# A change to a kernel

A Trainium2 kernel in Tile. Each change is traced through the code before it is run; then its result is given, and at the end why.

## The inputs

From the reference program:

~~~python
D_MODEL = 2048
BATCH = 1
SEQ = 256
DEPTH = 2
W_CONV = D_MODEL // 2
HEAD_DIM = 64
N_Q_HEADS = (D_MODEL // 2) // HEAD_DIM
N_KV_HEADS = N_Q_HEADS // 4
GQA_GROUP = N_Q_HEADS // N_KV_HEADS
W_ATT = N_Q_HEADS * HEAD_DIM
W_KV = N_KV_HEADS * HEAD_DIM
W_MIX = W_CONV + W_ATT
IN_SPLITS = [W_CONV, W_CONV, W_CONV, W_ATT, W_KV, W_KV, W_ATT]
W_IN = sum(IN_SPLITS)
CONV_WIDTH = 31
CONV_PAD = CONV_WIDTH // 2
WINDOW = 128
BLK = 128
NUM_BUCKETS = 32
MAX_DISTANCE = 128
PLE_DIM = 256
EPS = 1e-6
NEG = -1e30
N_MIXERS = 2
BLOCK = 128
NEG_INF = -1e30
RMS_EPS = 1e-6
FOX_HEAD_DIM = 64
FOX_HEADS = D_MODEL // FOX_HEAD_DIM
FOX_WIDTH = FOX_HEADS * FOX_HEAD_DIM
FOX_IN = 4 * FOX_WIDTH + FOX_HEADS
SWA_HEAD_DIM = 64
SWA_Q_HEADS = D_MODEL // SWA_HEAD_DIM
SWA_KV_HEADS = SWA_Q_HEADS // 8
SWA_GROUP = SWA_Q_HEADS // SWA_KV_HEADS
SWA_WINDOW = 128
SWA_WIDTH = SWA_Q_HEADS * SWA_HEAD_DIM
SWA_KV_WIDTH = SWA_KV_HEADS * SWA_HEAD_DIM
ROPE_THETA = 500000.0
def setup_inputs(seed=0):
    out = dict(first_inputs(seed))
    for name, value in second_inputs(seed + 1).items():
        if name != "x":
            out[name + "_2"] = value
    return out
def setup_inputs(seed=0):
    import zlib
    import numpy as np
    out = dict(_drawn_inputs(seed))
    spreads = {}
    factors = {'norm_g': 5.873,
     'conv_b': 4.519,
     'cln_g': 7.49,
     'cln_b': 8.0,
     'sink': 8.0,
     'pe_g': 4.456,
     'norm_g_2': 6.484,
     'swa_sinks_2': 35.066,
     'final_g_2': 7.501}
    for name, (base, spread) in spreads.items():
        noise = np.random.default_rng([zlib.crc32(name.encode()), seed]).standard_normal(out[name].shape)
        drawn = base * np.exp(spread * noise) if base else spread * noise
        out[name] = __import__('jax').numpy.asarray(drawn.astype(out[name].dtype))
    for name, factor in factors.items():
        out[name] = (out[name] * factor).astype(out[name].dtype)
    return out
~~~

## The kernel

This version passes the check below. Parts that the changes do not touch are left out, as marked.

~~~python
from contextlib import ExitStack
import numpy as np
import concourse.bass as bass
import concourse.tile as tile
from concourse import mybir
from concourse._compat import with_exitstack
from concourse.masks import make_identity
F32 = mybir.dt.float32
F32R = mybir.dt.float32r
AF = mybir.ActivationFunctionType
ALU = mybir.AluOpType
PSUM = bass.MemoryType.PSUM
DRAM = bass.MemoryType.DRAM
P = 128
T = 256
D = 2048
KC = D // P
NP = KC // 2
EPS = 1e-6
NEG = -1e30
TAPS = 31
PAD = TAPS // 2
AW = T + 2 * PAD
ROPE_HALF = 8
ROPE_THETA = 500000.0
CONV_PER_TICK = 4
WAIT_P, WAIT_V = 4, 2
@with_exitstack
def block_kernel(ctx: ExitStack, tc: tile.TileContext, I, out):
    nc = tc.nc
    V, A, G, PE = nc.vector, nc.scalar, nc.gpsimd, nc.tensor
    def pool(name, bufs, **kw):
        return ctx.enter_context(tc.tile_pool(name=name, bufs=bufs, **kw))
    cp = pool("const", 1)
    hp = pool("state", 1)
    opp = pool("operand", 1)
    wp = pool("weights", 1)
    ap_ = pool("attn", 1)
# ... lines 39 to 41 left out
    def work(name, shape=(P, 2, T)):
        return ap_.tile(list(shape), F32, tag=name, bufs=3 if name == "t" else 2, name=name)
    def mm_bank():
        return pp.tile([P, 2, T], F32, tag="mm", bufs=2, name="mm")
    def s_bank():
        return pp.tile([P, 2, T], F32, tag="s", bufs=2, name="s")
    def pt_bank():
        return pp.tile([P, 2, T], F32, tag="pt", bufs=2, name="pt")
    def o_bank():
        return pp.tile([P, 2, T], F32, tag="o", bufs=1, name="o")
    def cv_bank():
        return pp.tile([P, 2, T], F32, tag="cv", bufs=1, name="cv")
    def op_pair():
        hi = opp.tile([P, 2, T], F32R, tag="oh", bufs=12, name="oh")
        lo = opp.tile([P, 2, T], F32R, tag="ol", bufs=12, name="ol")
        return hi, lo
    background = []
    def start(gen, delay=0):
        background.append([delay, gen])
    def tick():
        for item in list(background):
            item[0] -= 1
            while item[0] <= 0:
                try:
                    item[0] = next(item[1])
                except StopIteration:
                    background.remove(item)
                    break
    def drain(gens=None):
        while any(gens is None or item[1] in gens for item in background):
            tick()
    h = [hp.tile([P, 2, T], F32, tag=f"h{j}", name=f"h{j}") for j in range(NP)]
    vec = cp.tile([P, 8, KC], F32, name="vec")
    cvec = cp.tile([P, 3, 2, 8], F32, name="cvec")
    sinkb = cp.tile([P, 2, 16], F32, name="sinkb")
    ssinkb = cp.tile([P, 32], F32, name="ssinkb")
    nsinkb = cp.tile([P, 2, 16], F32, name="nsinkb")
    nssinkb = cp.tile([P, 32], F32, name="nssinkb")
    bf = cp.tile([32, 1], F32, name="bf")
    mask = cp.tile([P, T], F32, name="mask")
    rbx = cp.tile([33, 16], F32, name="rbx")
    selr = cp.tile([P, 32], F32, name="selr")
    sel = cp.tile([P, 32], F32R, name="sel")
    ident = cp.tile([P, P], F32, name="ident")
    ones = cp.tile([P, 2], F32, name="ones")
    onesq = cp.tile([P, P], F32, name="onesq")
    cwh = cp.tile([P, 2, 8, TAPS], F32, name="cwh")
    chalf = cp.tile([P, 3, 2, 8], F32, name="chalf")
    peh = cp.tile([P, 2, KC], F32, name="peh")
    fgn = cp.tile([P, KC], F32, name="fgn")
    bd = dp.tile([16, 512], F32, name="bd")
    bdr = dp.tile([16, P, 512], F32, name="bdr")
    def load_h(js):
        for j in js:
            nc.sync.dma_start(out=h[j], in_=I["x"][:, 2 * j:2 * j + 2, :])
    def load_consts():
        nc.sync.dma_start(out=cvec, in_=I["cvec"])
        cw = work("t", (P, 2, 8, TAPS))
        nc.sync.dma_start(out=cw, in_=I["convw"])
        V.tensor_scalar(out=cwh, in0=cw, scalar1=0.5, scalar2=None, op0=ALU.mult)
        V.tensor_scalar(out=chalf, in0=cvec, scalar1=0.5, scalar2=None, op0=ALU.mult)
    def load_more_consts():
# ... lines 104 to 111 left out
        V.tensor_scalar(out=nsinkb, in0=sinkb, scalar1=-1.0, scalar2=None, op0=ALU.mult)
        V.tensor_scalar(out=nssinkb, in0=ssinkb, scalar1=-1.0, scalar2=None, op0=ALU.mult)
        V.tensor_scalar(out=peh, in0=vec[:, 2:4, :], scalar1=0.5, scalar2=None, op0=ALU.mult)
        V.tensor_tensor(out=fgn, in0=vec[:, 4, :], in1=vec[:, 5, :], op=ALU.mult)
        V.tensor_copy(out=sel, in_=selr)
        yield 2
        ps = o_bank()
        PE.matmul(out=ps[0:16].rearrange("p a t -> p (a t)"), lhsT=rbx, rhs=onehot,
                  start=True, stop=True)
        brow = work("t", (16, 512))
        V.tensor_copy(out=brow, in_=ps[0:16].rearrange("p a t -> p (a t)"))
        nc.sync.dma_start(out=bd, in_=brow)
        for g in range(4):
            yield 5
            nc.sync.dma_start(out=bdr[4 * g:4 * g + 4].rearrange("h p t -> p h t"),
                              in_=bd[None, 4 * g:4 * g + 4, :].broadcast_to([P, 4, 512]))
    def load_bias(g2):
        b = ap_.tile([P, 2, 3 * P], F32, tag="bias", bufs=2, name="bias")
        base = bdr[2 * g2:2 * g2 + 2]
        src = bass.AP(tensor=base.tensor, offset=base.offset + 127,
                      ap=[[511, P], [512 * P, 2], [1, 3 * P]])
        nc.sync.dma_start(out=b, in_=src)
        return b
    count = [0]
    early = {}
    def load_unit(src):
        raw = wp.tile([P, 1024], F32, tag="wraw", bufs=4, name="wraw")
        nc.sync.dma_start(out=raw, in_=src)
        return raw
    def unit(src, pool_every, key=None):
        raw = early.pop(key) if key in early else load_unit(src)
        hi = wp.tile([P, 1024], F32R, tag="whi", bufs=3, name="whi")
        lo = wp.tile([P, 1024], F32R, tag="wlo", bufs=3, name="wlo")
        A.copy(out=hi, in_=raw)
        count[0] += 1
        eng = G if pool_every and count[0] % pool_every == 0 else V
        eng.tensor_tensor(out=lo, in0=raw, in1=hi.bitcast(F32), op=ALU.subtract)
        return hi, lo
    def gemm_half(ps, w, chunk, a, kh, op, pool_every, first, last):
        hi, lo = unit(w[chunk, kh], pool_every, key=(w.tensor.name, w.offset, chunk, kh))
        for k in range(8):
            c = kh * 8 + k
            xh, xl = op[c // 2][0][:, c % 2, :], op[c // 2][1][:, c % 2, :]
            PE.matmul(out=ps[:, a, :], lhsT=hi[:, k * P:(k + 1) * P], rhs=xh,
                      start=(first and k == 0), stop=False)
            PE.matmul(out=ps[:, a, :], lhsT=hi[:, k * P:(k + 1) * P], rhs=xl,
                      start=False, stop=False)
        for k in range(8):
            c = kh * 8 + k
            xh = op[c // 2][0][:, c % 2, :]
            PE.matmul(out=ps[:, a, :], lhsT=lo[:, k * P:(k + 1) * P], rhs=xh,
                      start=False, stop=(last and k == 7))
        tick()
    def gemm_pair(w, pair, op, pool_every, khs=(0, 1)):
        ps = mm_bank()
        for a in range(2):
            for n, kh in enumerate(khs):
                gemm_half(ps, w, 2 * pair + a, a, kh, op, pool_every, n == 0, n == 1)
        return ps
    def gemm_two_pairs(w, pairs, op, pool_every, khs=(0, 1), before_second=None):
        ps = [mm_bank(), mm_bank()]
        order = [(0, 0, 0), (1, 0, 0), (0, 0, 1), (0, 1, 0), (0, 1, 1), (1, 0, 1), (1, 1, 0),
                 (1, 1, 1)]
        for i, (b, a, n) in enumerate(order):
            if n == 1 and before_second is not None:
                before_second()
                before_second = None
            gemm_half(ps[b], w, 2 * pairs[b] + a, a, khs[n], op, pool_every, n == 0, n == 1)
            if i == 4:
                yield ps[0]
        yield ps[1]
    def gemm_all(w, op, pool_every, khs=(0, 1), before_second=None, n=NP):
        yield from gemm_two_pairs(w, (0, 1), op, pool_every, khs, before_second)
        for j in range(2, n):
            yield gemm_pair(w, j, op, pool_every, khs)
    def gemm_tok(w, op, pool_every, second):
        pss = [mm_bank()[:, 0, :], second()[:, 0, :]]
        for u in range(4):
            hi, lo = unit(w[u], pool_every)
            for k in range(4):
                c = 4 * u + k
                for t in range(2):
                    xh = op[c // 2][0][:, c % 2, t * P:(t + 1) * P]
                    xl = op[c // 2][1][:, c % 2, t * P:(t + 1) * P]
                    wh, wl = hi[:, k * T:(k + 1) * T], lo[:, k * T:(k + 1) * T]
                    PE.matmul(out=pss[t], lhsT=xh, rhs=wh, start=(c == 0), stop=False)
                    PE.matmul(out=pss[t], lhsT=xl, rhs=wh, start=False, stop=False)
                    PE.matmul(out=pss[t], lhsT=xh, rhs=wl, start=False, stop=(c == KC - 1))
            tick()
        return pss
    def bc2(t):
        return t[:, None, :].broadcast_to([P, 2, T])
    def times_R(ps, R):
        z = work("z")
        V.tensor_tensor(out=z, in0=ps, in1=bc2(R), op=ALU.mult)
        return z
    def split_into(hi, lo, src, scale=None):
        if scale is None:
            A.copy(out=hi, in_=src)
            V.tensor_tensor(out=lo, in0=src, in1=hi.bitcast(F32), op=ALU.subtract)
        else:
            A.activation(out=hi, in_=src, func=AF.Copy, scale=scale)
            V.scalar_tensor_tensor(out=lo, in0=src, scalar=scale, in1=hi.bitcast(F32),
                                   op0=ALU.mult, op1=ALU.subtract)
    def split(src, scale=None):
        hi, lo = op_pair()
        split_into(hi, lo, src, scale)
        return hi, lo
    def scaled_split(src, gcols, on_dve=False):
        hi, lo = op_pair()
        for a in range(2):
# ... lines 223 to 232 left out
    class SumSq:
        def __init__(self, tag="acc"):
            self.tag, self.acc = tag, None
        def add(self, src, gcols=None):
            first = self.acc is None
            if first:
                self.acc = ap_.tile([P, 2, T], F32, tag=self.tag, bufs=1, name="acc")
                sq = self.acc
            else:
                sq = work("t")
            if gcols is None:
                A.activation(out=sq, in_=src, func=AF.Square)
            else:
                for a in range(2):
                    A.activation(out=sq[:, a, :], in_=src[:, a, :], func=AF.Square,
                                 scale=gcols[:, a:a + 1])
            if not first:
                V.tensor_tensor(out=self.acc, in0=self.acc, in1=sq, op=ALU.add)
        def fold(self):
            V.tensor_tensor(out=self.acc[:, 0, :], in0=self.acc[:, 0, :], in1=self.acc[:, 1, :],
                            op=ALU.add)
        def add_chunk(self, src):
            sq = work("t", (P, T))
            A.activation(out=sq, in_=src, func=AF.Square)
            V.tensor_tensor(out=self.acc[:, 0, :], in0=self.acc[:, 0, :], in1=sq, op=ALU.add)
        def token_sums(self):
            ps = o_bank()
            for t in range(2):
                PE.matmul(out=ps[:, 0, 2 * t:2 * t + 2], lhsT=self.acc[:, 0, t * P:(t + 1) * P],
                          rhs=ones, start=True, stop=True)
            return ps[:, 0, 0:4:2]
    def rsqrt_small(v, n):
        y = sp.tile([P, n], F32, tag="rs_y", bufs=4, name="rs_y")
        iv, iy = v.bitcast(mybir.dt.int32), y.bitcast(mybir.dt.int32)
        V.tensor_scalar(out=iy, in0=iv, scalar1=1, scalar2=None, op0=ALU.arith_shift_right)
        V.tensor_scalar(out=iy, in0=iy, scalar1=-1, scalar2=0x5F3759DF, op0=ALU.mult, op1=ALU.add)
        for _ in range(3):
            t1 = sp.tile([P, n], F32, tag="rs_t", bufs=4, name="rs_t")
            V.tensor_tensor(out=t1, in0=y, in1=y, op=ALU.mult)
            V.scalar_tensor_tensor(out=t1, in0=t1, scalar=-0.5, in1=v, op0=ALU.mult, op1=ALU.mult)
            y2 = sp.tile([P, n], F32, tag="rs_y", bufs=4, name="rs_y")
# ... lines 274 to 276 left out
    def mean_eps(ps, n, extra=None):
        v = sp.tile([P, 2], F32, tag="rs_v", bufs=2, name="rs_v")
        if extra is not None:
            u = sp.tile([P, 2], F32, tag="rs_u", bufs=2, name="rs_u")
            V.tensor_tensor(out=u, in0=ps, in1=extra, op=ALU.mult)
            ps = u
        V.tensor_scalar(out=v, in0=ps, scalar1=1.0 / n, scalar2=EPS, op0=ALU.mult, op1=ALU.add)
        return v
    def rows_psum(col):
        ps = o_bank()
        for t in range(2):
            PE.transpose(out=ps[:, 0, t * P:(t + 1) * P],
                         in_=col[:, t:t + 1].broadcast_to([P, P]), identity=ident)
        return ps[:, 0, :]
    def to_rows(col, R):
        A.copy(out=R, in_=rows_psum(col))
    def row_tile(name):
        return ap_.tile([P, T], F32, tag="R", bufs=4, name=name)
    def norm_gen(ss, n, box, wait=(1, 2)):
        ss.fold()
        yield wait[0]
        box[0] = rsqrt_small(mean_eps(ss.token_sums(), n), 2)
        yield wait[1]
        R = row_tile("R")
        to_rows(box[0], R)
        box[1] = R
    def silu2(ps, R, name):
        z = times_R(ps, R)
        t = work("t")
        A.activation(out=t, in_=z, func=AF.Tanh, scale=0.5)
        g = work(name)
        V.scalar_tensor_tensor(out=g, in0=t, scalar=1.0, in1=z, op0=ALU.add, op1=ALU.mult)
        return g
    vv = ap_.tile([P, 3584], F32R, tag="vv", name="vv")
    vg = vv[:, 0:2560].rearrange("p (k g s d) -> p k g s d", k=2, g=4, s=5)
    vf = vv.rearrange("p (b k c s d) -> p b k c s d", b=2, k=2, c=2, s=7)
    kdh = ap_.tile([P, 2, 4, T], F32R, tag="kdh", name="kdh")
    kdl = ap_.tile([P, 4, T], F32R, tag="kdl", name="kdl")
    def attend_gen(q, k_of, c, mask_of, keys, gate, dst, v_of,
                   sink=None, nsink=None, extra=None, norm_on_act=False):
        sc = [s_bank(), s_bank()]
        for qt in range(2):
            n = keys[qt]
            qs = slice(qt * P, (qt + 1) * P)
            for hh in range(2):
                PE.matmul(out=sc[hh][:, qt, 0:n], lhsT=q[:, 2 * c + hh, qs],
                          rhs=k_of(hh)[0][:, 0:n], start=True, stop=False)
            for hh in range(2):
                r = slice(64 * hh, 64 * hh + 64)
                PE.matmul(out=sc[hh][:, qt, 0:n], lhsT=q[r, 2 * c + hh, qs],
                          rhs=k_of(hh)[1][:, 0:n], start=False, stop=(extra is None))
            if extra is not None:
                for hh in range(2):
                    l, r = extra(hh)
                    PE.matmul(out=sc[hh][:, qt, 0:n], lhsT=l, rhs=r[:, 0:n], start=False, stop=True)
        pr = ap_.tile([P, 2, 2, T], F32, tag="pr", bufs=2, name="pr")
        mx = sp.tile([P, 2, 2], F32, tag="mx", bufs=2, name="mx")
        for hh in range(2):
            for qt in range(2):
                n = keys[qt]
                V.tensor_tensor_reduce(out=pr[:, hh, qt, 0:n], in0=sc[hh][:, qt, 0:n],
                                       in1=mask_of(hh, qt), scale=1.0, scalar=NEG, op0=ALU.add,
                                       op1=ALU.max, accum_out=mx[:, hh, qt:qt + 1])
        negm = sp.tile([P, 2, 2], F32, tag="negm", bufs=2, name="negm")
# ... lines 341 to 346 left out
        sm = sp.tile([P, 2, 2], F32, tag="sm", bufs=2, name="sm")
# ... lines 348 to 352 left out
        if sink is not None:
            es = sp.tile([P, 2, 2], F32, tag="es", bufs=2, name="es")
# ... lines 355 to 358 left out
        rd = sp.tile([P, 2, 2], F32, tag="rd", bufs=2, name="rd")
        V.reciprocal(out=rd, in_=sm)
        for hh in range(2):
            for qt in range(2):
                p, r = pr[:, hh, qt, 0:keys[qt]], rd[:, hh, qt:qt + 1]
                if norm_on_act:
                    A.activation(out=p, in_=p, func=AF.Copy, scale=r)
                else:
                    V.tensor_scalar(out=p, in0=p, scalar1=r, scalar2=None, op0=ALU.mult)
        yield WAIT_P
        pth, ptl = [], []
        for hh in range(2):
            ps = pt_bank()
            for kt in range(2):
                for qt in range(2):
                    if kt * P >= keys[qt]:
                        continue
                    PE.transpose(out=ps[:, kt, qt * P:(qt + 1) * P],
                                 in_=pr[:, hh, qt, kt * P:(kt + 1) * P], identity=ident)
            ph = ap_.tile([P, 2, T], F32R, tag="pth", bufs=2, name="pth")
            pl = ap_.tile([P, 2, T], F32R, tag="ptl", bufs=2, name="ptl")
            psf, phf, plf = (x.rearrange("p a t -> p (a t)") for x in (ps, ph, pl))
            spans = [(0, 512)] if keys[0] == T else [(0, 256), (384, 512)]
            for a, b in spans:
                A.copy(out=phf[:, a:b], in_=psf[:, a:b])
                V.tensor_tensor(out=plf[:, a:b], in0=psf[:, a:b], in1=phf[:, a:b].bitcast(F32),
                                op=ALU.subtract)
            pth.append(ph)
            ptl.append(pl)
        yield WAIT_V
        late = gate[0] is None
        while gate[0] is None:
            yield 1
        if late and c:
            yield 1
        gate_c = gate[0][:, c, :]
        o = o_bank()
        for hh in range(2):
            for kt in range(2):
                q0 = 0 if kt * P < keys[0] else P
                vhl, v0 = v_of(hh, kt)
                PE.matmul(out=o[:, hh, q0:], lhsT=vhl, rhs=pth[hh][:, kt, q0:],
                          start=(kt == 0), stop=False)
                PE.matmul(out=o[:, hh, q0:], lhsT=v0, rhs=ptl[hh][:, kt, q0:], start=False,
                          stop=(kt == 1))
        y = ap_.tile([P, T], F32, tag="y", bufs=2, name="y")
        for hh in range(2):
            r = slice(64 * hh, 64 * hh + 64)
            A.copy(out=y[r], in_=o[64 - 64 * hh:128 - 64 * hh, hh, :])
            V.tensor_tensor(out=y[r], in0=o[r, hh, :], in1=y[r], op=ALU.add)
        V.tensor_tensor(out=y, in0=y, in1=gate_c, op=ALU.mult)
        split_into(dst[0][:, c, :], dst[1][:, c, :], y, 0.5)
    def q_stack(src):
        q = ap_.tile([P, 4, T], F32R, tag="q", bufs=2, name="q")
        for hh in range(2):
            r = slice(64 * hh, 64 * hh + 64)
            o = slice(64 - 64 * hh, 128 - 64 * hh)
            A.activation(out=q[r, hh::2, :], in_=src[r], func=AF.Copy, scale=0.125)
            V.scalar_tensor_tensor(out=q[o, hh::2, :], in0=src[r], scalar=0.125,
                                   in1=q[r, hh::2, :].bitcast(F32), op0=ALU.mult,
                                   op1=ALU.subtract)
        return q
    def zero_v():
        G.memset(vv.bitcast(F32), 0.0)
    def kdup(ks):
        hi, lo = kdh[:, 0], kdl
        for s in range(2):
            r = slice(64 * s, 64 * s + 64)
            o = slice(64 - 64 * s, 128 - 64 * s)
            A.copy(out=hi[r, s::2, :], in_=ks[r])
            V.tensor_tensor(out=lo[r, s::2, :], in0=ks[r], in1=hi[r, s::2, :].bitcast(F32),
                            op=ALU.subtract)
            A.copy(out=hi[o, s::2, :], in_=ks[r])
            V.tensor_copy(out=lo[o, s::2, :], in_=lo[r, s::2, :].bitcast(F32))
    def k_gqa(g):
        return lambda hh: (kdh[:, 0, g, :], kdl[64 * hh:64 * hh + 64, g, :])
    def v_gqa(pss, rcol):
        for t in range(2):
            src = pss[t].rearrange("p (g d) -> p g d", g=4)
            for s in (1, 3):
                A.activation(out=vg[:, t, :, s, :], in_=src, func=AF.Copy, scale=rcol[:, t:t + 1])
            V.scalar_tensor_tensor(out=vg[:, t, :, 2, :], in0=src, scalar=rcol[:, t:t + 1],
                                   in1=vg[:, t, :, 1, :].bitcast(F32), op0=ALU.mult,
                                   op1=ALU.subtract)
    def v_gqa_op(g):
        def v_of(hh, kt):
            v = vg[:, kt, g].rearrange("p s d -> p (s d)")
            return v[:, 64 + 64 * hh:192 + 64 * hh], v[:, 192 - 192 * hh:320 - 192 * hh]
        return v_of
    def v_pair_op(b, c):
        def v_of(hh, kt):
            v = vf[:, b, kt, c].rearrange("p s d -> p (s d)")
            return v[:, 320 * hh:320 * hh + P], v[:, P + 64 * hh:256 + 64 * hh]
        return v_of
    class Next:
        def __init__(self, gcols, second=None):
            self.op, self.ss, self.gcols = [], SumSq("acc"), gcols
            self.second = second
            self.ss2 = SumSq("acc2") if second is not None else None
        def operand(self, j, on_dve=False):
            self.op.append(scaled_split(h[j], self.gcols[:, 2 * j:2 * j + 2], on_dve))
        def squares(self, j):
            self.ss.add(h[j])
            if self.second is not None:
                self.ss2.add(h[j], self.second[:, 2 * j:2 * j + 2])
        def __call__(self, j):
            self.operand(j)
            self.squares(j)
    def layer1(i, cur, nxt, PW=1, PO=3):
        w = I["w_in"][i]
        xop = cur.op
        VAL, GLU, AZ, Q, K, BZ = 0, 4, 8, 12, 16, 17
        apad = hp.tile([P, 8, AW], F32, tag="apad", name="apad")
        G.memset(apad[:, :, 0:PAD], 0.0)
        G.memset(apad[:, :, PAD + T:], 0.0)
        acc = [hp.tile([P, 2, T], F32, tag=f"ca{j}", name="ca") for j in range(4)]
        box = [None, None]
        if i:
            start(norm_gen(cur.ss, D, box))
        conv_ready = [0]
        def conv_gen():
            for j in range(4):
                while conv_ready[0] <= j:
                    yield 1
                cv = cv_bank()
                n = 0
                for tap in range(TAPS):
                    for a in range(2):
                        c = 2 * j + a
                        src = apad[:, c, tap:tap + T]
                        wt = cwh[:, i, c, tap:tap + 1]
                        if tap == 0:
                            V.tensor_scalar(out=cv[:, a, :], in0=src, scalar1=wt,
                                            scalar2=cvec[:, 0, i, c:c + 1], op0=ALU.mult,
                                            op1=ALU.add)
                        else:
                            V.scalar_tensor_tensor(out=cv[:, a, :], in0=src, scalar=wt,
                                                   in1=cv[:, a, :], op0=ALU.mult, op1=ALU.add)
                        n += 1
                        if n % CONV_PER_TICK == 0:
                            yield 1
                A.copy(out=acc[j], in_=cv)
            s = work("t")
            V.tensor_tensor(out=s, in0=acc[0], in1=acc[1], op=ALU.add)
            for j in range(2, 4):
                V.tensor_tensor(out=s, in0=s, in1=acc[j], op=ALU.add)
            yield 3
            ps = o_bank()
            for a in range(2):
                PE.matmul(out=ps[:, 0, :], lhsT=onesq, rhs=s[:, a, :], start=(a == 0),
                          stop=(a == 1))
            mu = row_tile("mu")
            A.activation(out=mu, in_=ps[:, 0, :], func=AF.Copy, scale=1.0 / 1024)
            lss = SumSq("acc2")
            for j in range(4):
                V.tensor_tensor(out=acc[j], in0=acc[j], in1=bc2(mu), op=ALU.subtract)
                lss.add(acc[j])
            lbox = [None, None]
            yield from norm_gen(lss, 1024, lbox, (3, 3))
            for j in range(4):
                V.tensor_tensor(out=acc[j], in0=acc[j], in1=bc2(lbox[1]), op=ALU.mult)
                t = work("t")
                for a in range(2):
                    c = 2 * j + a
                    A.activation(out=t[:, a, :], in_=acc[j][:, a, :], func=AF.Tanh,
                                 scale=chalf[:, 1, i, c:c + 1], bias=chalf[:, 2, i, c:c + 1])
                    V.tensor_scalar(out=acc[j][:, a, :], in0=acc[j][:, a, :],
                                    scalar1=cvec[:, 1, i, c:c + 1], scalar2=cvec[:, 2, i, c:c + 1],
                                    op0=ALU.mult, op1=ALU.add)
                V.scalar_tensor_tensor(out=acc[j], in0=t, scalar=1.0, in1=acc[j], op0=ALU.add,
                                       op1=ALU.mult)
                yield 1
        def conv_in(j, first=False):
            if first:
                pg, pv = None, None
                for ps in gemm_two_pairs(w, (GLU + j, VAL + j), xop, PW,
                                         before_second=lambda: None):
                    if pg is None:
                        pg = ps
                        if box[1] is None and not i:
                            pass
                        z = times_R(pg, box[1])
                        t = work("t")
                        A.activation(out=t, in_=z, func=AF.Tanh, scale=0.5)
                    else:
                        pv = ps
            else:
                pg = gemm_pair(w, GLU + j, xop, PW)
                z = times_R(pg, box[1])
                t = work("t")
                A.activation(out=t, in_=z, func=AF.Tanh, scale=0.5)
                pv = gemm_pair(w, VAL + j, xop, PW)
            z2 = times_R(pv, box[1])
            V.scalar_tensor_tensor(out=apad[:, 2 * j:2 * j + 2, PAD:PAD + T], in0=t, scalar=1.0,
                                   in1=z2, op0=ALU.add, op1=ALU.mult)
            conv_ready[0] = j + 1
        ybs, agens = [], []
        def attend(j):
            bias = [load_bias(2 * j), load_bias(2 * j + 1)]
            q = q_stack(times_R(gemm_pair(w, Q + j, xop, PW), box[1]))
            gate = [None]
            dst = op_pair()
            for c in range(2):
                hd = 4 * j + 2 * c
                b = bias[c]
                g = attend_gen(q, k_gqa(j), c,
                               lambda hh, qt, b=b: b[:, hh, P - P * qt:P - P * qt + T], (T, T),
                               gate, dst, v_gqa_op(j), sink=sinkb[:, i, hd:hd + 2],
                               nsink=nsinkb[:, i, hd:hd + 2], norm_on_act=True)
                start(g, 2 + 2 * c)
                agens.append(g)
            gate[0] = silu2(gemm_pair(w, BZ + j, xop, PW), box[1], "gate")
            ybs.append(dst)
        ea = [None]
        e = [None] * NP
        ess = SumSq("acc2")
        pq = [None]
        def ple_units(us, bank):
            if pq[0] is None:
                z = work("z")
                nc.sync.dma_start(out=z, in_=I["p"][i])
                pq[0] = ap_.tile([P, 4, T], F32R, tag="q", bufs=2, name="pq")
                split_into(pq[0][:, 0:2, :], pq[0][:, 2:4, :], z)
                yield 3
            ph, pl = pq[0][:, 0:2, :], pq[0][:, 2:4, :]
            for u in us:
                hi, lo = unit(I["w_pe"][i, u], PW)
                hi = hi.rearrange("p (k n) -> p k n", k=2)
                lo = lo.rearrange("p (k n) -> p k n", k=2)
                for b in range(2):
                    ps = bank()
                    for a in range(2):
                        cs = slice((2 * b + a) * P, (2 * b + a + 1) * P)
                        for k in range(2):
                            PE.matmul(out=ps[:, a, :], lhsT=hi[:, k, cs], rhs=ph[:, k, :],
                                      start=(k == 0), stop=False)
                            PE.matmul(out=ps[:, a, :], lhsT=hi[:, k, cs], rhs=pl[:, k, :],
                                      start=False, stop=False)
                            PE.matmul(out=ps[:, a, :], lhsT=lo[:, k, cs], rhs=ph[:, k, :],
                                      start=False, stop=(k == 1))
                    j = 2 * u + b
                    V.tensor_copy(out=e[j], in_=ps)
                    ess.add(ps)
                    yield 1
        def ple_late():
            yield from ple_units((2, 3), cv_bank)
            eb = [None, None]
            yield from norm_gen(ess, D, eb)
            for j in range(NP):
                for a in range(2):
                    V.scalar_tensor_tensor(out=e[j][:, a, :], in0=e[j][:, a, :],
                                           scalar=peh[:, i, 2 * j + a:2 * j + a + 1], in1=eb[1],
                                           op0=ALU.mult, op1=ALU.mult)
                yield 1
        if i == 0:
            gl = [None]
            def first_norm():
                for j in range(NP):
                    cur.squares(j)
                yield 1
                load_consts()
                yield from norm_gen(cur.ss, D, box, (2, 1))
                start(load_more_consts())
            start(first_norm())
        conv_in(0, first=True)
        cg = conv_gen()
        start(cg)
        kdup(times_R(gemm_pair(w, K, xop, PW), box[1]))
        v_gqa(gemm_tok(I["w_v"][i], xop, PW, s_bank), box[0])
        conv_in(1)
        attend(0)
        conv_in(2)
        conv_in(3)
        attend(1)
        attend(2)
        attend(3)
        for j in range(4):
            g = silu2(gemm_pair(w, AZ + j, xop, PW), box[1], "gate")
            if j == 0:
                g0 = g
                continue
            if j == 1:
                drain([cg])
                V.tensor_tensor(out=acc[0], in0=g0, in1=acc[0], op=ALU.mult)
                et = hp.tile([P, 4, 2, T], F32, tag="apad", name="ea")
                e[0:4] = [et[:, k] for k in range(4)]
                pg = ple_units((0, 1), cv_bank)
                start(pg, 1)
            V.tensor_tensor(out=acc[j], in0=g, in1=acc[j], op=ALU.mult)
        drain(agens + [pg])
        yas = [split(acc[j], 0.25) for j in range(4)]
        e[4:8] = [hp.tile([P, 2, T], F32, tag=f"ca{j}", name="eb") for j in range(4)]
        yop = yas + ybs
        pl = ple_late()
        start(pl, 3)
        pop = []
        for j, ps in enumerate(gemm_all(I["w_out"][i], yop, PO, khs=(1, 0))):
            V.tensor_tensor(out=h[j], in0=ps, in1=h[j], op=ALU.add)
            pop.append(split(h[j]))
        drain([pl])
        for j, ps in enumerate(gemm_all(I["w_pg"][i], pop, PO)):
            t = work("t")
            A.activation(out=t, in_=ps, func=AF.Tanh, scale=0.5)
            V.scalar_tensor_tensor(out=t, in0=t, scalar=1.0, in1=e[j], op0=ALU.add, op1=ALU.mult)
            V.tensor_tensor(out=h[j], in0=h[j], in1=t, op=ALU.add)
            nxt(j)
    ctx.enter_context(tc.manual_schedule(engines={mybir.EngineType.PE}))
    nc.sync.dma_start(out=vec, in_=I["vec"])
    wn = I["w_in"][0]
    load_h([0])
    early[(wn.tensor.name, wn.offset, 8, 0)] = load_unit(wn[8, 0])
    load_h([1, 2, 3])
    early[(wn.tensor.name, wn.offset, 0, 0)] = load_unit(wn[0, 0])
    load_h([4, 5, 6, 7])
    make_identity(nc, ident)
# ... lines 674 to 677 left out
    n0 = Next(vec[:, 0, :])
    for j in range(NP):
        n0.operand(j, on_dve=(j % 2 == 1))
    n1 = Next(vec[:, 1, :])
    layer1(0, n0, n1)
    n2 = Next(fgn, vec[:, 4, :])
    layer1(1, n1, n2)
    CK = (P, T)
    causal = lambda hh, qt: mask[:, P:T] if qt == 0 else mask
    PW, PO = 2, 3
    def y_pairs():
        eh = hp.tile([P, 4, 2, T], F32R, tag="apad", name="yh")
        return [op_pair() if j < 4 else
                (eh[:, j - 4], hp.tile([P, 2, T], F32R, tag=f"ca{j - 4}", name="yl"))
                for j in range(NP)]
    xop = n2.op
    R1 = row_tile("R1")
    R = row_tile("R")
    rcol = sp.tile([P, 2], F32, tag="rcol", name="rcol")
    def fox_norm():
        n2.ss.fold()
        n2.ss2.fold()
        yield 2
        c1 = rsqrt_small(mean_eps(n2.ss.token_sums(), D), 2)
        c1sq = sp.tile([P, 2], F32, tag="c1sq", name="c1sq")
        V.tensor_tensor(out=c1sq, in0=c1, in1=c1, op=ALU.mult)
        c2 = rsqrt_small(mean_eps(n2.ss2.token_sums(), D, extra=c1sq), 2)
        V.tensor_tensor(out=rcol, in0=c1, in1=c2, op=ALU.mult)
        yield 2
        to_rows(rcol, R)
        to_rows(c1, R1)
        zero_v()
    cneg = ap_.tile([P, T], F32R, tag="bias", bufs=2, name="cneg")
    def forget_gates():
        fraw = wp.tile([P, 1024], F32, tag="wraw", bufs=4, name="wraw")
        nc.sync.dma_start(out=fraw[:, 0:512], in_=I["w_f"])
        V.memset(fraw[:, 512:608], 0.0)
        fhi = wp.tile([P, 1024], F32R, tag="whi", bufs=3, name="whi")
        flo = wp.tile([P, 1024], F32R, tag="wlo", bufs=3, name="wlo")
        A.copy(out=fhi[:, 0:608], in_=fraw[:, 0:608])
        V.tensor_tensor(out=flo[:, 0:608], in0=fraw[:, 0:608], in1=fhi[:, 0:608].bitcast(F32),
                        op=ALU.subtract)
# ... lines 720 to 727 left out
        V.tensor_tensor(out=fz, in0=fp[0:32, 0, :], in1=R[0:32, :], op=ALU.mult)
        V.tensor_scalar(out=fz, in0=fz, scalar1=bf[:, 0:1], scalar2=None, op0=ALU.add)
# ... lines 730 to 733 left out
        V.tensor_scalar(out=fz, in0=fz, scalar1=0.0, scalar2=None, op0=ALU.min)
        V.tensor_tensor(out=fa, in0=fa, in1=fz, op=ALU.subtract)
        cur, nxt = fa, fz
# ... lines 737 to 749 left out
    def k_split(ps, b):
        ks = times_R(ps, R)
        kh, kl = kdh[:, b], kdl[:, 2 * b:2 * b + 2, :]
        for hh in range(2):
            r = slice(64 * hh, 64 * hh + 64)
            o = slice(64 - 64 * hh, 128 - 64 * hh)
            A.copy(out=kh[r, hh::2, :], in_=ks[r])
            V.tensor_tensor(out=kl[r], in0=ks[r], in1=kh[r, hh::2, :].bitcast(F32),
                            op=ALU.subtract)
            A.copy(out=kh[o, hh::2, :], in_=ks[r])
        return kh, kl
    for j in range(NP):
        b = j % 2
        if j == 0:
            qk = gemm_two_pairs(w, (0, 8), xop, PW)
            q = q_stack(times_R(next(qk), R))
            kh, kl = k_split(next(qk), b)
        else:
            q = q_stack(times_R(gemm_pair(w, j, xop, PW), R))
            kh, kl = k_split(gemm_pair(w, 8 + j, xop, PW), b)
        if j == 0:
            forget_gates()
        gate = [None]
        for c in range(2):
            hd = 4 * j + 2 * c
            k_of = lambda hh, c=c, kh=kh, kl=kl: (kh[:, 2 * c + hh, :],
                                                  kl[64 * hh:64 * hh + 64, c, :])
            start(attend_gen(q, k_of, c, causal, CK, gate, yop[j], v_pair_op(b, c),
                             extra=lambda hh, hd=hd: (
                                 sel[64 * hh:64 * hh + 64, hd + hh:hd + hh + 1]
                                 .broadcast_to([64, P]), cneg[64 * hh:64 * hh + 64])),
                  (2 if j else 4) + 2 * c)
        pss = gemm_tok(I["w_foxv"][j], xop, PW, cv_bank)
        for t in range(2):
            for c in range(2):
                src = pss[t].rearrange("p (c h d) -> p c h d", c=2, h=2)[:, c]
                dh, dl, dh2 = (vf[:, b, t, c, x::4, :] for x in range(3))
                A.activation(out=dh, in_=src, func=AF.Copy, scale=rcol[:, t:t + 1])
                V.scalar_tensor_tensor(out=dl, in0=src, scalar=rcol[:, t:t + 1],
                                       in1=dh.bitcast(F32), op0=ALU.mult, op1=ALU.subtract)
                V.tensor_copy(out=dh2, in_=dh.bitcast(F32))
        gate[0] = silu2(gemm_pair(w, 16 + j, xop, PW), R, "gate")
        for a in range(2):
            V.scalar_tensor_tensor(out=h[j][:, a, :], in0=h[j][:, a, :],
                                   scalar=vec[:, 4, 2 * j + a:2 * j + a + 1], in1=R1,
                                   op0=ALU.mult, op1=ALU.mult)
    n3 = Next(vec[:, 6, :])
    for j, ps in enumerate(gemm_all(I["w_fox_out"], yop, PO, before_second=drain)):
        V.tensor_tensor(out=h[j], in0=ps, in1=h[j], op=ALU.add)
        n3(j)
    xop = n3.op
    box = [None, None]
    ropec = ap_.tile([P, T], F32, tag="bias", bufs=2, name="ropec")
    ropes = ap_.tile([P, T], F32, tag="bias", bufs=2, name="ropes")
# ... lines 804 to 806 left out
    def swa_norm():
        yield from norm_gen(n3.ss, D, box)
        V.tensor_tensor(out=ropec, in0=ropec, in1=box[1], op=ALU.mult)
        V.tensor_tensor(out=ropes, in0=ropes, in1=box[1], op=ALU.mult)
        zero_v()
    start(swa_norm())
    shuf = list(range(8, 16)) + list(range(0, 8)) + list(range(16, 32))
    def rope(ps):
        sh = work("t")
        V.stream_shuffle(out=sh, in_=ps, mask=shuf)
        z = work("z")
        V.tensor_tensor(out=z, in0=ps, in1=bc2(ropec), op=ALU.mult)
        V.tensor_tensor(out=sh, in0=sh, in1=bc2(ropes), op=ALU.mult)
        V.tensor_tensor(out=z, in0=z, in1=sh, op=ALU.add)
        return z
# ... lines 822 to 828 left out
    def swa_attend(j, q, delay):
        for c in range(2):
            hd = 4 * j + 2 * c
            start(attend_gen(q, k_gqa(j // 2), c, causal, CK, gates[j], yop[j],
                             v_gqa_op(j // 2), sink=ssinkb[:, hd:hd + 2],
                             nsink=nssinkb[:, hd:hd + 2]), delay + 2 * c)
    def swa_q(j):
        return q_stack(rope(gemm_pair(w, j, xop, PW)))
    def swa_gate(j):
        gates[j][0] = silu2(gemm_pair(w, 9 + j, xop, PW), box[1], "gate")
# ... lines 839 to 848 left out
    def final_scale(c):
        A.activation(out=h[c // 2][:, c % 2, :], in_=h[c // 2][:, c % 2, :], func=AF.Copy,
                     scale=vec[:, 7, c:c + 1])
    w = I["w_swa_out"]
    for j, ps in enumerate(gemm_all(w, yop, PO, before_second=drain, n=NP - 1)):
        V.tensor_tensor(out=h[j], in0=ps, in1=h[j], op=ALU.add)
# ... lines 855 to 859 left out
        ps, hl = mm_bank(), h[NP - 1][:, a, :]
        for kh in range(2):
            gemm_half(ps, w, KC - 2 + a, a, kh, yop, PO, kh == 0, kh == 1)
        V.tensor_tensor(out=hl, in0=ps[:, a, :], in1=hl, op=ALU.add)
        fss.add_chunk(hl)
        final_scale(KC - 2 + a)
    ps = rows_psum(rsqrt_small(mean_eps(fss.token_sums(), D), 2))
    for j in range(NP):
        V.tensor_tensor(out=h[j], in0=h[j], in1=bc2(ps), op=ALU.mult)
# ... lines 869 to 894 left out
def _chunks(w):
    n = w.shape[1] // P
    return np.ascontiguousarray(
        w.reshape(2, 8, P, n, P).transpose(3, 0, 2, 1, 4).reshape(n, 2, P, 8 * P))
def _wide(w):
    n = w.shape[1] // T
    return np.ascontiguousarray(
        w.reshape(4, 4, P, n, T).transpose(3, 0, 2, 1, 4).reshape(n, 4, P, 4 * T))
def _cols(v):
    v = v.reshape(*v.shape[:-1], v.shape[-1] // P, P)
    return np.ascontiguousarray(np.moveaxis(v, -1, 0))
def kernel(**inputs):
# ... lines 907 to 942 left out
    for name, v in arr.items():
        v = np.ascontiguousarray(v)
        arrays[f"in_{name}"] = v
        ins[name] = nc.dram_tensor(f"in_{name}", v.shape, mybir.dt.from_np(v.dtype),
                                   kind="ExternalInput").ap()
    out = nc.dram_tensor("out_0", (P, KC, T), F32, kind="ExternalOutput").ap()
# ... lines 949 to 954 left out
~~~

## The check

Each version is built for the chip and then run in the instruction-level simulator with its race detector on. The run must end, and the outputs must be finite and agree with the reference within bounds. A version can fail by a data race, a semaphore race, a deadlock, NaN or inf, wrong values, a read of memory that it has not written, or a refusal by the build. The simulator fills memory that was never written with NaN and refuses most reads of bytes that still belong to an earlier tile. Tile gives a tile its slot at its first write; tiles of one tag take their slots in the order in which the code first writes them, while other ready work may be reordered; a deadlock over slots is found when the kernel is built.

## Change 1, to the kernel above

~~~diff
--- before.py
+++ after.py
@@ -132,23 +132,24 @@
                       ap=[[511, P], [512 * P, 2], [1, 3 * P]])
         nc.sync.dma_start(out=b, in_=src)
         return b
-    count = [0]
+    share = [0.0]
     early = {}
     def load_unit(src):
         raw = wp.tile([P, 1024], F32, tag="wraw", bufs=4, name="wraw")
         nc.sync.dma_start(out=raw, in_=src)
         return raw
-    def unit(src, pool_every, key=None):
+    def unit(src, on_pool, key=None):
         raw = early.pop(key) if key in early else load_unit(src)
         hi = wp.tile([P, 1024], F32R, tag="whi", bufs=3, name="whi")
         lo = wp.tile([P, 1024], F32R, tag="wlo", bufs=3, name="wlo")
         A.copy(out=hi, in_=raw)
-        count[0] += 1
-        eng = G if pool_every and count[0] % pool_every == 0 else V
+        share[0] += on_pool
+        eng = G if share[0] >= 0.999 else V
+        share[0] -= share[0] >= 0.999
         eng.tensor_tensor(out=lo, in0=raw, in1=hi.bitcast(F32), op=ALU.subtract)
         return hi, lo
-    def gemm_half(ps, w, chunk, a, kh, op, pool_every, first, last):
-        hi, lo = unit(w[chunk, kh], pool_every, key=(w.tensor.name, w.offset, chunk, kh))
+    def gemm_half(ps, w, chunk, a, kh, op, on_pool, first, last):
+        hi, lo = unit(w[chunk, kh], on_pool, key=(w.tensor.name, w.offset, chunk, kh))
         for k in range(8):
             c = kh * 8 + k
             xh, xl = op[c // 2][0][:, c % 2, :], op[c // 2][1][:, c % 2, :]
@@ -162,13 +163,13 @@
             PE.matmul(out=ps[:, a, :], lhsT=lo[:, k * P:(k + 1) * P], rhs=xh,
                       start=False, stop=(last and k == 7))
         tick()
-    def gemm_pair(w, pair, op, pool_every, khs=(0, 1)):
+    def gemm_pair(w, pair, op, on_pool, khs=(0, 1)):
         ps = mm_bank()
         for a in range(2):
             for n, kh in enumerate(khs):
-                gemm_half(ps, w, 2 * pair + a, a, kh, op, pool_every, n == 0, n == 1)
+                gemm_half(ps, w, 2 * pair + a, a, kh, op, on_pool, n == 0, n == 1)
         return ps
-    def gemm_two_pairs(w, pairs, op, pool_every, khs=(0, 1), before_second=None):
+    def gemm_two_pairs(w, pairs, op, on_pool, khs=(0, 1), before_second=None):
         ps = [mm_bank(), mm_bank()]
         order = [(0, 0, 0), (1, 0, 0), (0, 0, 1), (0, 1, 0), (0, 1, 1), (1, 0, 1), (1, 1, 0),
                  (1, 1, 1)]
@@ -176,18 +177,18 @@
             if n == 1 and before_second is not None:
                 before_second()
                 before_second = None
-            gemm_half(ps[b], w, 2 * pairs[b] + a, a, khs[n], op, pool_every, n == 0, n == 1)
+            gemm_half(ps[b], w, 2 * pairs[b] + a, a, khs[n], op, on_pool, n == 0, n == 1)
             if i == 4:
                 yield ps[0]
         yield ps[1]
-    def gemm_all(w, op, pool_every, khs=(0, 1), before_second=None, n=NP):
-        yield from gemm_two_pairs(w, (0, 1), op, pool_every, khs, before_second)
+    def gemm_all(w, op, on_pool, khs=(0, 1), before_second=None, n=NP):
+        yield from gemm_two_pairs(w, (0, 1), op, on_pool, khs, before_second)
         for j in range(2, n):
-            yield gemm_pair(w, j, op, pool_every, khs)
-    def gemm_tok(w, op, pool_every, second):
+            yield gemm_pair(w, j, op, on_pool, khs)
+    def gemm_tok(w, op, on_pool, second):
         pss = [mm_bank()[:, 0, :], second()[:, 0, :]]
         for u in range(4):
-            hi, lo = unit(w[u], pool_every)
+            hi, lo = unit(w[u], on_pool)
             for k in range(4):
                 c = 4 * u + k
                 for t in range(2):
@@ -300,11 +301,11 @@
         R = row_tile("R")
         to_rows(box[0], R)
         box[1] = R
-    def silu2(ps, R, name):
+    def silu2(ps, R, name, g=None):
         z = times_R(ps, R)
         t = work("t")
         A.activation(out=t, in_=z, func=AF.Tanh, scale=0.5)
-        g = work(name)
+        g = work(name) if g is None else g
         V.scalar_tensor_tensor(out=g, in0=t, scalar=1.0, in1=z, op0=ALU.add, op1=ALU.mult)
         return g
     vv = ap_.tile([P, 3584], F32R, tag="vv", name="vv")
@@ -386,12 +387,6 @@
             pth.append(ph)
             ptl.append(pl)
         yield WAIT_V
-        late = gate[0] is None
-        while gate[0] is None:
-            yield 1
-        if late and c:
-            yield 1
-        gate_c = gate[0][:, c, :]
         o = o_bank()
         for hh in range(2):
             for kt in range(2):
@@ -406,7 +401,9 @@
             r = slice(64 * hh, 64 * hh + 64)
             A.copy(out=y[r], in_=o[64 - 64 * hh:128 - 64 * hh, hh, :])
             V.tensor_tensor(out=y[r], in0=o[r, hh, :], in1=y[r], op=ALU.add)
-        V.tensor_tensor(out=y, in0=y, in1=gate_c, op=ALU.mult)
+        while gate[0] is None:
+            yield 1
+        V.tensor_tensor(out=y, in0=y, in1=gate[0][:, c, :], op=ALU.mult)
         split_into(dst[0][:, c, :], dst[1][:, c, :], y, 0.5)
     def q_stack(src):
         q = ap_.tile([P, 4, T], F32R, tag="q", bufs=2, name="q")
@@ -464,7 +461,7 @@
         def __call__(self, j):
             self.operand(j)
             self.squares(j)
-    def layer1(i, cur, nxt, PW=1, PO=3):
+    def layer1(i, cur, nxt, PW=1.0, PO=0.333):
         w = I["w_in"][i]
         xop = cur.op
         VAL, GLU, AZ, Q, K, BZ = 0, 4, 8, 12, 16, 17
@@ -498,6 +495,9 @@
                         if n % CONV_PER_TICK == 0:
                             yield 1
                 A.copy(out=acc[j], in_=cv)
+            et = hp.tile([P, 4, 2, T], F32, tag="apad", name="ea")
+            e[0:4] = [et[:, k] for k in range(4)]
+            start(pe0, 2)
             s = work("t")
             V.tensor_tensor(out=s, in0=acc[0], in1=acc[1], op=ALU.add)
             for j in range(2, 4):
@@ -513,6 +513,7 @@
             for j in range(4):
                 V.tensor_tensor(out=acc[j], in0=acc[j], in1=bc2(mu), op=ALU.subtract)
                 lss.add(acc[j])
+                yield 1
             lbox = [None, None]
             yield from norm_gen(lss, 1024, lbox, (3, 3))
             for j in range(4):
@@ -527,6 +528,9 @@
                                     op0=ALU.mult, op1=ALU.add)
                 V.scalar_tensor_tensor(out=acc[j], in0=t, scalar=1.0, in1=acc[j], op0=ALU.add,
                                        op1=ALU.mult)
+                while azs[j] is None:
+                    yield 1
+                V.tensor_tensor(out=acc[j], in0=azs[j], in1=acc[j], op=ALU.mult)
                 yield 1
         def conv_in(j, first=False):
             if first:
@@ -569,7 +573,7 @@
                 agens.append(g)
             gate[0] = silu2(gemm_pair(w, BZ + j, xop, PW), box[1], "gate")
             ybs.append(dst)
-        ea = [None]
+        azs = [None] * 4
         e = [None] * NP
         ess = SumSq("acc2")
         pq = [None]
@@ -610,8 +614,8 @@
                                            scalar=peh[:, i, 2 * j + a:2 * j + a + 1], in1=eb[1],
                                            op0=ALU.mult, op1=ALU.mult)
                 yield 1
+        pe0 = ple_units((0, 1), cv_bank)
         if i == 0:
-            gl = [None]
             def first_norm():
                 for j in range(NP):
                     cur.squares(j)
@@ -632,20 +636,11 @@
         attend(1)
         attend(2)
         attend(3)
+        early_z = ap_.tile([P, 2, 2, T], F32, tag="pr", bufs=2, name="early_z")
         for j in range(4):
-            g = silu2(gemm_pair(w, AZ + j, xop, PW), box[1], "gate")
-            if j == 0:
-                g0 = g
-                continue
-            if j == 1:
-                drain([cg])
-                V.tensor_tensor(out=acc[0], in0=g0, in1=acc[0], op=ALU.mult)
-                et = hp.tile([P, 4, 2, T], F32, tag="apad", name="ea")
-                e[0:4] = [et[:, k] for k in range(4)]
-                pg = ple_units((0, 1), cv_bank)
-                start(pg, 1)
-            V.tensor_tensor(out=acc[j], in0=g, in1=acc[j], op=ALU.mult)
-        drain(agens + [pg])
+            azs[j] = silu2(gemm_pair(w, AZ + j, xop, PW), box[1], "gate",
+                           early_z[:, j] if j < 2 else None)
+        drain(agens + [cg, pe0])
         yas = [split(acc[j], 0.25) for j in range(4)]
         e[4:8] = [hp.tile([P, 2, T], F32, tag=f"ca{j}", name="eb") for j in range(4)]
         yop = yas + ybs
@@ -684,7 +679,7 @@
     layer1(1, n1, n2)
     CK = (P, T)
     causal = lambda hh, qt: mask[:, P:T] if qt == 0 else mask
-    PW, PO = 2, 3
+    PW, PO = 0.5, 0.333
     def y_pairs():
         eh = hp.tile([P, 4, 2, T], F32R, tag="apad", name="yh")
         return [op_pair() if j < 4 else
@@ -778,7 +773,7 @@
                              extra=lambda hh, hd=hd: (
                                  sel[64 * hh:64 * hh + 64, hd + hh:hd + hh + 1]
                                  .broadcast_to([64, P]), cneg[64 * hh:64 * hh + 64])),
-                  (2 if j else 4) + 2 * c)
+                  (2 if j else 4) - (j == NP - 1) + 2 * c)
         pss = gemm_tok(I["w_foxv"][j], xop, PW, cv_bank)
         for t in range(2):
             for c in range(2):
~~~

### Trace

1. The hunks in order.
- `count` becomes `share`: `unit` picks G or V for the `wlo` subtract from a running fraction. `pool_every` is renamed in the gemm helpers.
- `silu2` gains an optional output tile.
- `attend_gen`: the wait for `gate[0]` moves behind the `o` matmuls and the first `y` writes (tags `o` 1 buf, `y` 2).
- `layer1` defaults are 1.0 and 0.333.
- `conv_gen`: after the taps it allocates `et` (tag `apad`), fills `e[0:4]` and runs `start(pe0, 2)`. It yields 1 per `lss.add`, waits for `azs[j]`, and multiplies the gate into `acc[j]`.
- `azs` replaces `ea`, and `pe0 = ple_units((0, 1), cv_bank)` is created early.
- The AZ loop writes `azs`. Two entries go in `early_z` (tag `pr`, 2 bufs) and two in tag `gate` (2 bufs). One drain covers `agens + [cg, pe0]`.
- Later layers get PW 0.5 and PO 0.333, and the last fox attend starts one tick sooner.

2. Share. With 1.0 every unit goes to G and the remainder is 0, as `count % 1 == 0` did. With 0.333 about every third or fourth unit goes to G. With 0.5 it is every second. The operands `raw`, `hi` and `lo` are all SBUF, so G is legal for each. Rounding near 0.999 only chooses the engine. This closes.

3. Gate wait. Could the tag `y` run out? Only `c` = 0 and 1 of one `j` can hold `y` while waiting. The gate comes from `gate[0] = silu2(gemm_pair(w, BZ + j ...` in the same `attend`, which touches neither `y` nor `o`. The last `o` read is `V.tensor_tensor(out=y[r], in0=o[r, hh, :]`, before the wait, so the single `o` bank is free. This closes.

4. Tick count in layer 0, with tick 1 the first after `start(cg)`. K takes 1-4, `gemm_tok` 5-8, `conv_in(1)` 9-16, `attend(0)` 17-24, `conv_in(2)` 25-32, `conv_in(3)` 33-40, `attend(1)` 41-48, `attend(2)` 49-56, `attend(3)` 57-64 and AZ 65-80. Each conv `j` issues 62 operations with 15 yields (n = 4..60).
- j=0 runs from tick 1 to 16. `conv_ready` is still 1 at 16, so it yields once.
- j=1 runs 17-32, j=2 runs 33-48, and j=3 begins at 48 and ends at 63.
So `start(pe0, 2)` happens in tick 63.

5. `early_z` in tag `pr`. Are both `attend(3)` tiles finished? Its generators start with delays 2 and 4 during BZ, ticks 61-64, so their `pr` tiles are written at 62 and 64. The transposes follow `yield WAIT_P` = 4, at 66 and 68 if no left-out line yields. The first `early_z` write comes after tick 68. Any unseen yields (attend_gen is partly left out) cannot be settled here. On the printed lines this closes. `azs[2]` and `azs[3]` take `gate` slots whose readers are done by tick 70, before their writes after 76 and 80.

6. `pq` in tag `q` is written at tick 65. The `attend(2)` tile was last read by scores at tick 56, so a slot is free. `et` in `apad` comes after the last tap, whose reads are already traced, so that slot releases too.

7. Tag `acc2`. Both `lss = SumSq("acc2")` in `conv_gen` and `ess = SumSq("acc2")` use it, with `bufs=1`. The old code ran `drain([cg])` before starting `pg`, so `lss` was dead when `ess` began. Does that still hold? `tick` walks `list(background)`, so `pe0`, appended in tick 63, is first decremented in 64.
- Tick 63: `cg` does `s`, then `yield 3`.
- Tick 65: `pe0` builds `pq`, then `yield 3`.
- Tick 66: `cg` does `mu`, then `lss.add(acc[0])`, the first write of the `lss` tile. It takes the only `acc2` slot and yields 1.
- Ticks 67, 68, 69: `cg` adds for j = 1, 2, 3.
- Tick 68, after `cg`: `pe0` runs u=0, b=0. It writes a cv bank, copies it to `e[0]`, and `ess.add(ps)` first-writes the `ess` tile.
- Tick 69: `pe0` runs b=1, with matmuls into a second cv bank.
- Tick 70: `cg` enters `norm_gen` with `ss.fold()` and yields 3.
- Tick 73: `ss.token_sums()` runs, whose PE matmul has `lhsT=self.acc[:, 0, ...]`, the last read of the `lss` tile.

8. So the new `acc2` tile is first written at 68, while its predecessor is read until 73. Could the scheduler merely delay the Square until 73? On ScalarE alone it might, so the other links need testing. The Square is `A.activation(out=sq, in_=src, func=AF.Square)` with `src` = the first cv bank. `cv_bank` has `bufs=1`. Hence:
- The `token_sums` matmul of tick 73 must precede release of `lss.acc`.
- The Square of tick 68 waits for that release.
- Release of the first cv bank waits for the Square.
- The tick 69 matmuls into the second cv bank wait for that bank.
- PE is under `tc.manual_schedule(engines={mybir.EngineType.PE})`, so its order is the written one, and the tick 73 matmul stands behind the tick 69 matmuls.
The chain closes on itself. The Trainium skill (PSUM page) says that TensorE matmuls start and complete in program order, so the engine offers no way round either.

9. Could the tick spacing differ enough to escape? The two generators are spaced by their own yields from one common start: `cg` reaches its last `lss` read 10 ticks after the start, and `pe0` reaches b=1 at 6. Neither the AZ gemms nor `drain` alters these counts, since both advance by the same `tick`. No `azs` wait lies before tick 73. The left-out parts (rsqrt_small, load_more_consts) do not sit between these points. The cycle is present on every schedule, in layer 0 first.

10. The rest, briefly. The `azs` loop reads after its `is None` wait, and `t` is consumed before it. `yas` is built after `drain(agens + [cg, pe0])`. The earlier fox start gives j=7 delays 1 and 3. The `v` operand is read by the `o` matmuls after WAIT_P and WAIT_V, at ticks 7 and 9 at the earliest, while the `gemm_tok` is ticks 1-4 and the `vf` writes are traced right after. This closes.

11. Weighing. The one fault is the single `acc2` slot shared by `lss` and `ess`, now interleaved, with the single cv bank and fixed PE order completing a cycle. It is certain from the printed lines, and slot cycles are found when the kernel is built. The forecast is a deadlock reported by the build.

Verdict before the run: it deadlocks (chance of passing: 4 in 100).

### Result

The version deadlocked.

~~~text
DeadlockException: Deadlock detected!
Tile bias_8111 (needed by I-8112, InstDMACopy from kernel.py::133) is waiting for a slot of tag 'bias' (without tag= or offset=, a tile's tag is its name) of pool 'attn' (bufs=2); all of that tag's slots are held by bias_7119, bias_7121.
Tile apad_6262 (needed by I-6263, InstMemset from kernel.py::469) is waiting for a slot of tag 'apad' (without tag= or offset=, a tile's tag is its name) of pool 'state' (bufs=1); all of that tag's slots are held by ea_3222.
Tile acc_3512 (needed by I-3513, InstActivation from kernel.py::245) is waiting for a slot of tag 'acc2' of pool 'attn' (bufs=1); all of that tag's slots are held by acc_3369.
Tile cv_3554 (needed by I-3555, InstMatmult from kernel.py::597) is waiting for a slot of tag 'cv' (without tag= or offset=, a tile's tag is its name) of pool 'psum' (bufs=1); all of that tag's slots are held by cv_3498.
Tile whi_3644 (needed by I-3646, InstTensorCopy from kernel.py::145) is waiting for a slot of tag 'whi' (without tag= or offset=, a tile's tag is its name) of pool 'weights' (bufs=3); all of that tag's slots are held by whi_3494, whi_3573, whi_3621.
Tile wraw_3808 (needed by I-3809, InstDMACopy from kernel.py::139) is waiting for a slot of tag 'wraw' (without tag= or offset=, a tile's tag is its name) of pool 'weights' (bufs=4); all of that tag's slots are held by wraw_3642, wraw_3689, wraw_3725, wraw_3778.
If the tiles on a line above must be live at the same time, raise bufs= for their tag or give some of them another tag.
  line 944, in kernel: with tile.TileContext(nc) as tc:
~~~

## Trying a fix

Steps 7 and 8 found it: `acc_3512` is `ess`, held off by `acc_3369`, `lss`; `cv_3554` waits for `cv_3498`, whose Square needs `acc_3512`. Moving `lss` to tag `acc` separates them: `cur.ss` is finished, and `nxt.ss` is first written after `drain([pl])`.

~~~diff
--- before.py
+++ after.py
@@ -510,5 +510,5 @@
             mu = row_tile("mu")
             A.activation(out=mu, in_=ps[:, 0, :], func=AF.Copy, scale=1.0 / 1024)
-            lss = SumSq("acc2")
+            lss = SumSq("acc")
             for j in range(4):
                 V.tensor_tensor(out=acc[j], in0=acc[j], in1=bc2(mu), op=ALU.subtract)
~~~

The `acc2` slot is then free when `ess` starts, so the cv bank is released without the later `token_sums` matmul. Tag `acc` already has one slot of the same shape, so no space is added. Its uses follow one another: `cur.ss`, `lss`, `nxt.ss`. The remaining risk is a fault hidden behind the first: left-out yields before `early_z`, or a late gate in `swa_attend` that keeps both `y` slots occupied. Chance of passing: 87 in 100.

The patched version passed the check.

The run confirms that the build now orders both layers and that the check passes; the patched version was not run on a chip. The patch cures the fault by separate slots. It adds no wait of its own in the code and gives up nothing of the change: the `pe0` overlap, the late gate wait and `early_z` stay. Moving `ess` to tag `acc` instead also looks open; no run tested it.

## Why change 1 failed

A tile that needs a held slot waits for the last use of the tile in it, so that use must not stand behind work that waits, directly or through other slots, for the new tile. Here `bufs=1` on `acc2` and `cv` makes the waits, and `tc.manual_schedule(engines={mybir.EngineType.PE})` fixes the order that closes the cycle. Before the change, `drain([cg])` ahead of `start(pg, 1)` kept `lss` finished before `ess` began.

On a chip. The build stops while the instructions are being ordered, so no program exists and nothing reaches a chip.

The trace in hindsight. Steps 7 and 8 decided it, and both hold. Step 2 is false in one detail: with 1.0 the remainder is 0 only until the first unit with 0.333, because `share` carries its fraction into layer 1; this only bears on the choice of engine. Step 3 closed too early: it took the gate from `attend` alone, while the gate of `swa_attend` is set by `swa_gate`, whose calls are left out. The patched version keeps that late wait and passes, so no deadlock comes from it. Step 5 rested on left-out lines of `attend_gen` and said so. The failing run names no waiting tile of tag `pr`, but the build stopped before the `conv_gen` multiplies that read `early_z` could be ordered, so it does not settle that doubt in full. The patched version keeps `early_z` in tag `pr` and passes, so that allocation builds and gives right values there.

To carry over. When a change lets two background generators overlap that a drain used to separate, list every tag that both use and count whether its slots suffice for the tiles that are now live together. Where they do not, follow what waits for the second tile, through other slots such as the `cv` bank and through each fixed engine order, and see whether the first tile's last use stands behind it.
